# A change to a kernel

A Trainium2 kernel in Tile. Each change is traced through the code before it is run; then its result is given, and at the end why.

## The inputs

From the reference program:

~~~python
D_MODEL = 1024
BATCH = 1
SEQ = 256
DEPTH = 2
GRID_W = 64
CTX_LEN = 256
NA_HEADS = 8
NA_HEAD_DIM = 64
NA_KH = 8
NA_KW = 16
NA_W = NA_HEADS * NA_HEAD_DIM
MLA_HEADS = 8
MLA_NOPE = 64
MLA_ROPE = 32
MLA_V = 64
MLA_Q_LORA = 256
MLA_KV_LORA = 128
MLA_OUT_W = MLA_HEADS * MLA_V
ROPE_THETA = 10000.0
Q_BLOCK = 128
MIX_W = NA_W + MLA_OUT_W
IN_COLS = 3 * NA_W + MLA_Q_LORA + MLA_KV_LORA + MLA_ROPE
SPLITS = [NA_W, 2 * NA_W, 3 * NA_W, 3 * NA_W + MLA_Q_LORA, 3 * NA_W + MLA_Q_LORA + MLA_KV_LORA]
POOL_WINDOWS = (2, 4, 8, 16)
POOL_GROUPS = len(POOL_WINDOWS)
POOL_GROUP = D_MODEL // POOL_GROUPS
FFN_DIM = 2816
N_EXPERTS = 8
TOP_K = 2
EXPERT_DIM = 3584
N_ATTN_LAYERS = (DEPTH + 1) // 2
N_POOL_LAYERS = DEPTH // 2
DEEPNORM_ALPHA = (2 * DEPTH) ** 0.25
DEEPNORM_BETA = (8 * DEPTH) ** -0.25
LN_EPS = 1e-5
RMS_EPS = 1e-6
kernel_name = 'hybrid_na_mla_pool_moe_trunk'
_drawn_inputs = setup_inputs
def setup_inputs(seed: int = 0) -> dict:
    key = jax.random.key(seed)
    ks = iter(jax.random.split(key, 40))
    def nrm(shape, scale):
        return jax.random.normal(next(ks), shape, jnp.float32) * scale
    D = D_MODEL
    beta = DEEPNORM_BETA
    return {
        'x': nrm((BATCH, SEQ, D), 1.0),
        'c': nrm((BATCH, D), 1.0),
        'ctx': nrm((BATCH, CTX_LEN, D), 1.0),
        'c_ctx': nrm((D,), 1.0),
        'mod_w': nrm((DEPTH, D, 6 * D), D ** -0.5),
        'mod_b': nrm((DEPTH, 6 * D), 0.02),
        'ln1_g': 1.0 + nrm((DEPTH, D), 0.02),
        'ln1_b': nrm((DEPTH, D), 0.02),
        'ln2_g': 1.0 + nrm((DEPTH, D), 0.02),
        'ln2_b': nrm((DEPTH, D), 0.02),
        'attn_w_in': nrm((N_ATTN_LAYERS, D, IN_COLS), D ** -0.5),
        'na_rel_bias': nrm((N_ATTN_LAYERS, NA_HEADS, 2 * NA_KH - 1, 2 * NA_KW - 1), 0.5),
        'mla_q_norm': 1.0 + nrm((N_ATTN_LAYERS, MLA_Q_LORA), 0.02),
        'mla_w_q_up': nrm((N_ATTN_LAYERS, MLA_Q_LORA, MLA_HEADS * (MLA_NOPE + MLA_ROPE)), MLA_Q_LORA ** -0.5),
        'mla_kv_norm': 1.0 + nrm((N_ATTN_LAYERS, MLA_KV_LORA), 0.02),
        'mla_w_kv_up': nrm((N_ATTN_LAYERS, MLA_KV_LORA, MLA_HEADS * (MLA_NOPE + MLA_V)), MLA_KV_LORA ** -0.5),
        'attn_w_out': nrm((N_ATTN_LAYERS, MIX_W, D), MIX_W ** -0.5 * beta),
        'ffn_w_gate': nrm((N_ATTN_LAYERS, D, FFN_DIM), D ** -0.5),
        'ffn_w_up': nrm((N_ATTN_LAYERS, D, FFN_DIM), D ** -0.5),
        'ffn_w_down': nrm((N_ATTN_LAYERS, FFN_DIM, D), FFN_DIM ** -0.5 * beta),
        'pool_w': nrm((N_POOL_LAYERS, POOL_GROUPS, POOL_GROUP, POOL_GROUP), POOL_GROUP ** -0.5 * beta),
        'pool_scale': 1.0 + nrm((N_POOL_LAYERS, D), 0.02),
        'moe_router': nrm((N_POOL_LAYERS, D, N_EXPERTS), D ** -0.5),
        'moe_w_gate': nrm((N_POOL_LAYERS, N_EXPERTS, D, EXPERT_DIM), D ** -0.5),
        'moe_w_up': nrm((N_POOL_LAYERS, N_EXPERTS, D, EXPERT_DIM), D ** -0.5),
        'moe_w_down': nrm((N_POOL_LAYERS, N_EXPERTS, EXPERT_DIM, D), EXPERT_DIM ** -0.5 * beta),
    }
def setup_inputs(seed=0):
    import zlib
    import numpy as np
    out = dict(_drawn_inputs(seed))
    spreads = {}
    factors = {'na_rel_bias': 4.786, 'mla_q_norm': 8.0, 'mla_kv_norm': 8.0, 'pool_scale': 23.898}
    for name, (base, spread) in spreads.items():
        noise = np.random.default_rng([zlib.crc32(name.encode()), seed]).standard_normal(out[name].shape)
        drawn = base * np.exp(spread * noise) if base else spread * noise
        out[name] = __import__('jax').numpy.asarray(drawn.astype(out[name].dtype))
    for name, factor in factors.items():
        out[name] = (out[name] * factor).astype(out[name].dtype)
    return out
~~~

## The kernel

This version passes the check below. Parts that the changes do not touch are left out, as marked.

~~~python
from contextlib import ExitStack
import numpy as np
import concourse.bass as bass
import concourse.tile as tile
from concourse import mybir
F32 = mybir.dt.float32
F32R = mybir.dt.float32r
I32 = mybir.dt.int32
AF = mybir.ActivationFunctionType
OP = mybir.AluOpType
AX = mybir.AxisListType
PSUM = bass.MemoryType.PSUM
SP = mybir.EngineType.SP
PE = mybir.EngineType.PE
P = 128
D = 1024
KB = D // P
S = 256
# ... lines 19 to 78 left out
        self.tiles, self.m = tiles, m
# ... lines 80 to 83 left out
class Trunk:
    def __init__(self, tc, I, out, dbg=None):
        self.tc, self.nc, self.I, self.out, self.dbg = tc, tc.nc, I, out, dbg or {}
# ... lines 87 to 90 left out
        return self.psp.tile([P, 512], F32, name=name, bufs=1 if name == "o" else 3)
    def acc(self):
        return self.psa.tile([P, 512], F32, name="acc")
# ... lines 94 to 97 left out
        return pool.tile([P, 2048], F32, name="wt")
# ... lines 99 to 106 left out
    def rsqrt(self, v, n):
# ... lines 108 to 112 left out
        V.tensor_scalar(y.bitcast(I32), i, -1.0, float(0x5f3759df), op0=OP.mult, op1=OP.add)
        for _ in range(3):
            V.tensor_mul(t, y, y)
            V.scalar_tensor_tensor(t, t, -0.5, v, op0=OP.mult, op1=OP.mult)
            V.scalar_tensor_tensor(y, t, 1.5, y, op0=OP.add, op1=OP.mult)
        return y
    def split(self, hi, lo, src, eng=None):
        nc = self.nc
        nc.scalar.copy(hi, src)
        return (eng or nc.vector).tensor_sub(lo, src, hi.bitcast(F32))
    def mm3(self, out, lh, ll, rh, rl, start, stop):
        nc = self.nc
        nc.tensor.matmul(out, lh, rh, start=start, stop=False, skip_group_check=True)
        nc.tensor.matmul(out, lh, rl, start=False, stop=False, skip_group_check=True)
        return nc.tensor.matmul(out, ll, rh, start=False, stop=stop, skip_group_check=True)
    def transposes(self, dst, srcs, copy, pool=None):
        nc = self.nc
        t = (pool or self.ps)()
        for j, s in enumerate(srcs):
            nc.tensor.transpose(t[0:s.shape[1], j * P:(j + 1) * P], s, self.ident)
        copy(dst, t)
    def new_stats(self):
        return self.sm.tile([P, NT, 2], F32, name="bmv")
    def rstd(self, mv):
# ... lines 137 to 141 left out
        V.scalar_tensor_tensor(nb, mv[:, :, 0], -1.0, r, op0=OP.mult, op1=OP.mult)
# ... lines 143 to 150 left out
    def build(self):
        tc, nc, I = self.tc, self.nc, self.I
        with ExitStack() as st:
# ... lines 154 to 167 left out
            self.ident = cst[:, C_ID:C_ID + P]
# ... lines 169 to 176 left out
    def columns(self, dst, vecs):
        n = dst.shape[1]
        row = self.const.tile([n, P], F32, name=f"row{n}")
        at = 0
# ... lines 181 to 185 left out
        self.nc.tensor.transpose(t[:, 0:n], row, self.ident[0:n, 0:n])
        self.nc.vector.tensor_copy(dst, t[:, 0:n])
    def vectors(self):
        nc, I = self.nc, self.I
# ... lines 190 to 199 left out
        nc, I = self.nc, self.I
# ... lines 201 to 211 left out
    def mod_tile(self, w):
# ... lines 213 to 215 left out
        raw = self.mp.tile([P, 512], F32, name="raw")
        nc.scalar.copy(raw, t)
        return raw
    def mod_sums(self, t, w):
        for k in range(8):
            q = k % 4
            self.nc.tensor.matmul(t[q * 32:q * 32 + 32], self.cS[:, k], w[k], start=(k < 4), stop=(k >= 4),
                                  skip_group_check=True)
    def mod_cols(self, raw, dst, bias):
        nc = self.nc
        t = self.ps()
        for j in range(4):
            nc.tensor.matmul(t[:, 2 * j:2 * j + 2], raw[:, j * P:(j + 1) * P], self.cst[:, C_SELT:C_SELT + 2],
                             start=(j == 0), stop=True, skip_group_check=True)
        nc.vector.tensor_add(dst, t[:, 0:8].rearrange("p (j v) -> p j v", v=2), bias[:, :, None].to_broadcast([P, 4, 2]))
    def mod_issue(self, layer, n, finish, pool=None, on_pe=False):
        nc, I = self.nc, self.I
# ... lines 233 to 236 left out
        acc = None if on_pe else self.mp.tile([P, 512], F32, name="raw")
        job = self.mod_parts(w, mb, acc, finish)
# ... lines 239 to 242 left out
    def mod_parts(self, w, mb, acc, finish):
        nc = self.nc
        if acc is None:
            t = self.ps()
            self.mod_sums(t, w)
            acc = self.mp.tile([P, 512], F32, name="raw")
            nc.vector.tensor_add(acc, t, mb)
            yield
            finish(acc, None, self.four)
            return
        for k in range(8):
            nc.vector.scalar_tensor_tensor(acc, w[k], self.ccol[:, k:k + 1], mb if k == 0 else acc, op0=OP.mult, op1=OP.add)
            if k % 2:
                yield
        finish(acc, self.mod_bank, self.ones)
# ... lines 258 to 266 left out
    def sum_rows(self, dst):
        def finish(acc, bank, rows):
            nc = self.nc
            t = self.ps(bank)
            nc.tensor.matmul(t, rows, acc, start=True, stop=True)
            nc.scalar.copy(dst, t)
        return finish
    def sum_cols(self, dst):
        def finish(acc, bank, rows):
            nc = self.nc
            t = self.ps(bank)
            for j in range(4):
                nc.tensor.matmul(t[:, j:j + 1], acc[:, j * P:(j + 1) * P], rows[:, 0:1], start=(j == 0), stop=True,
                                 skip_group_check=True)
            nc.vector.tensor_copy(dst, t[:, 0:4])
        return finish
    def layer0_attention(self):
        tc, nc, I = self.tc, self.nc, self.I
# ... lines 285 to 287 left out
        with ExitStack() as st:
# ... lines 289 to 307 left out
            def turn_x(x, c0, k2s, copy):
                for k2 in k2s:
                    self.transposes(xT[:, 2 * k2:2 * k2 + 2, c0:c0 + S], [x[:, tt, (2 * k2 + u) * P:(2 * k2 + u + 1) * P] for u in range(2) for tt in range(2)],
                                    lambda d, t: copy(d, t.rearrange("p (u q) -> p u q", u=2)))
            turn_x(xl, 0, range(4), nc.scalar.copy)
# ... lines 313 to 321 left out
            def modulated(half):
                for k in range(half * 4, half * 4 + 4):
                    h = tmp.tile([P, 512], F32, name="sc", bufs=4)
                    nc.vector.tensor_scalar(h[:, 0:S], xT[:, k, 0:S], mcol[:, 1, k, 0:1], mcol[:, 0, k, 0:1], op0=OP.mult, op1=OP.add)
# ... lines 326 to 351 left out
            outs = [(tt, self.acc(), 0 if tt < 2 else 256) for tt in range(4)]
# ... lines 353 to 362 left out
            for tt, t, c0 in outs:
                nc.scalar.copy(lat[:, tt, c0:416], t[:, c0:416])
# ... lines 365 to 368 left out
            junk = tmp.tile([P, S], F32, name="sc", bufs=4)
# ... lines 370 to 373 left out
            nc.vector.tensor_scalar(ss[:, 0:2], ss[:, 0:2], 1.0 / 256, RMS_EPS, op0=OP.mult, op1=OP.add)
            nc.vector.tensor_scalar(ss[:, 2:6], ss[:, 2:6], 1.0 / 128, RMS_EPS, op0=OP.mult, op1=OP.add)
            rs = self.rsqrt(ss, 6)
            for tt in range(4):
                if tt < 2:
                    nc.vector.tensor_scalar(lat[:, tt, 0:256], lat[:, tt, 0:256], rs[:, tt:tt + 1], None, op0=OP.mult)
                nc.vector.tensor_scalar(lat[:, tt, 256:384], lat[:, tt, 256:384], rs[:, 2 + tt:3 + tt], None, op0=OP.mult)
# ... lines 381 to 404 left out
            qcT = ap.tile([P, 2, S], F32, name="qcT")
            kvT = ap.tile([P, 512], F32, name="kvT")
            KT = ap.tile([96, 8, 512], F32, name="t16")
            QT = ap.tile([96, 8, S], F32, name="o8")
            def latents():
                for b in range(2):
                    self.transposes(qcT[:, b], [lat[:, tt, b * P:(b + 1) * P] for tt in range(2)],
                                    lambda d, t: nc.vector.tensor_scalar(d, t[:, 0:S], self.vcol[:, 48 + b:49 + b], None, op0=OP.mult))
                self.transposes(kvT, [lat[:, tt, 256:384] for tt in range(4)],
                                lambda d, t: nc.vector.tensor_scalar(d, t, self.vcol[:, 50:51], None, op0=OP.mult))
            def latent_keys():
                krT = tmp.tile([32, 512], F32, name="sc", bufs=4)
                self.transposes(krT, [lat[:, tt, 384:416] for tt in range(4)], lambda d, t: nc.vector.tensor_copy(d, t[0:32]))
                for h in range(8):
                    nc.gpsimd.tensor_copy(KT[64:96, h], krT)
                for h2 in range(4):
                    t = self.ps()
                    for u in range(2):
                        nc.tensor.matmul(t[u * 64:u * 64 + 64], wkv[:, 2 * h2 + u, 0:64], kvT, start=True, stop=True,
                                         skip_group_check=True)
                    for u in range(2):
                        nc.scalar.copy(KT[0:64, 2 * h2 + u], t[u * 64:u * 64 + 64])
            qn2 = ap.tile([P, 2048], F32, name="va")
            def latent_queries(tt):
                qn = qn2[:, tt * 1024:tt * 1024 + 768].rearrange("p (h f) -> p h f", f=96)
                for g in range(2):
                    t = self.ps()
                    for b in range(2):
                        nc.tensor.matmul(t[:, 0:384], qcT[:, b, tt * P:(tt + 1) * P], wq[:, b, g * 384:(g + 1) * 384],
                                         start=(b == 0), stop=(b == 1))
                    nc.scalar.copy(qn[:, g * 4:g * 4 + 4], t[:, 0:384].rearrange("p (h f) -> p h f", f=96))
                rope(qn[:, :, 64:96], tt, 8)
                return qn
            def turn_queries(qn, tt):
                for g in range(2):
                    self.transposes(QT[:, g * 4:g * 4 + 4, tt * P:(tt + 1) * P], [qn[:, g * 4 + j] for j in range(4)],
                                    lambda d, t: nc.scalar.copy(d, t[0:96].rearrange("p (h q) -> p h q", h=4)))
            qaT = ap.tile([P, 4, S], F32, name="qaT")
            kaT = ap.tile([P, 4, 512], F32, name="kaT")
            for j in range(4):
                t = self.ps()
                transposed(w, j, t, S)
                nc.vector.tensor_scalar(qaT[:, j], t[:, 0:S], 0.125, None, op0=OP.mult)
                if j == 0:
                    next_mod()
                if j == 2:
                    latents()
            w = wn
            wv = self.stream_rows(w_in[:, :, 1024:1536])
            next_mod()
            qns = []
            for j in range(4):
                t = self.ps()
                transposed(w, j, t, 512)
                nc.scalar.copy(kaT[:, j], t)
                if j < 2:
                    qns.append(latent_queries(j))
                if j == 1:
                    latent_keys()
                    next_mod()
                if j > 1:
                    turn_queries(qns[j - 2], j - 2)
            rb = I["na_rel_bias"]
            brev = [self.stream_slot()[:, 0:1536] for _ in range(2)]
            for rr in range(2):
                for h in range(8):
                    nc.sync.dma_start(brev[h // 4][rr * 64:rr * 64 + 64, (h % 4) * 384:(h % 4 + 1) * 384].rearrange("p (a b) -> p a b", a=6),
                                      bass.AP(tensor=rb.tensor, offset=rb.offset + h * 465 + (5 - rr) * 31 - 48,
                                              ap=[[1, 64], [31, 6], [1, 64]]))
            next_mod()
            va = ap.tile([P, 4, 512], F32, name="va")
            bias = ap.tile([P, 3200], F32, name="lw")[:, 0:3072].rearrange("p (h a b) -> p h a b", h=8, a=6)
            mask = self.cst[:, C_MASK:C_MASK + 64]
            bflat = bias.rearrange("p h a b -> p (h a) b")
            def bias_block(j):
                t = self.ps()
                nc.tensor.matmul(t, self.cst[:, C_REV:C_REV + P], brev[j // 3][:, (j % 3) * 512:(j % 3 + 1) * 512], start=True, stop=True)
                nc.vector.tensor_add(bflat[:, j * 8:j * 8 + 8], t.rearrange("p (a b) -> p a b", a=8),
                                     mask[:, None, :].to_broadcast([P, 8, 64]))
            self.rotate_o = False
# ... lines 485 to 491 stand in the diff
                    blk, u, qt = units[i + n]
                    h = (blk % 4) * 2 + u
                    qs = slice(qt * P, (qt + 1) * P)
                    if blk < 4:
                        nc.tensor.matmul(s_ps[n], qaT[u * 64:u * 64 + 64, blk, qs], kaT[u * 64:u * 64 + 64, blk], start=True, stop=False,
                                         skip_group_check=True)
                    else:
                        nc.tensor.matmul(s_ps[n], QT[:, h, qs], KT[:, h], start=True, stop=True)
                for n in range(2):
                    blk, u, qt = units[i + n]
                    if blk < 4:
                        nc.tensor.matmul(s_ps[n][:, 0:S], self.ident,
                                         bias[:, (blk % 4) * 2 + u, 2 - 2 * qt:6 - 2 * qt].rearrange("p a b -> p (a b)"),
                                         start=False, stop=True, skip_group_check=True)
                for n in range(2):
                    softmax(i + n, s_ps[n])
            def softmax(i, s_ps):
                blk, u, qt = units[i]
                h = (blk % 4) * 2 + u
                nmax = self.sm.tile([P, 1], F32, name="nmax", bufs=4)
                sc = tmp.tile([P, 512], F32, name="sc", bufs=4)
                scale = 1.0
                nc.vector.reduce_max(nmax, s_ps, axis=AX.X, negate=True)
                if blk >= 4:
                    scale = MLA_SCALE
                    nc.vector.tensor_scalar(nmax, nmax, scale, None, op0=OP.mult)
# ... lines 518 to 531 stand in the diff
                for kt in range(4):
                    for u in range(2):
                        h = (blk % 4) * 2 + u
                        nc.tensor.matmul(o_ps[u * 64:u * 64 + 64, 0:S], v[:, kt, h * 64:h * 64 + 64], PTs[blk, u][:, kt],
                                         start=(kt == 0), stop=(kt == 3), skip_group_check=True)
                self.split(oH[:, blk], oL[:, blk], o_ps[:, 0:S])
            def out_stream(half):
                hs = slice(half * 512, (half + 1) * 512)
                for b in (4, 0):
                    w = self.stream(w_out[:, b:b + 4, hs])
                    nc.gpsimd.tensor_mul(w, w, g1[:, None, hs].to_broadcast([P, 4, 512]))
                    ws[half, b] = w
            def out_split(half, blk, hl, eng=None):
                self.split(hl[:, 0], hl[:, 1], ws[half, blk // 4 * 4][:, blk % 4], eng)
                wp[half, blk] = hl
            def project(half, n):
                blk = blocks[n]
                w = wp[half, blk]
                for tt in range(2):
                    self.mm3(y_ps[tt][half], oH[:, blk, tt * P:(tt + 1) * P], oL[:, blk, tt * P:(tt + 1) * P], w[:, 0], w[:, 1],
                             n == 0, n == KB - 1)
            outs = [(tt, self.acc(), 0) for tt in range(4)]
            def meanwhile(k2):
                if k2 in (1, 2):
                    scores(2 * k2 - 2)
                if k2 > 1:
                    next_mod()
            natural(wv, 512, outs, meanwhile)
            for tt, t, _ in outs:
                nc.scalar.copy(va[:, tt], t)
            vm = e8k(0)
            oH = e8k(1, F32R).rearrange("p a (b q) -> p (a b) q", q=S)
            oL = e8k(2, F32R).rearrange("p a (b q) -> p (a b) q", q=S)
            for tt in range(4):
                t = self.acc()
                nc.tensor.matmul(t, kvT[:, tt * P:(tt + 1) * P], wkv[:, :, 64:128], start=True, stop=True)
                nc.scalar.copy(vm[:, tt], t)
            y_ps = [[self.acc()] for tt in range(2)]
            out_stream(0)
            later, w0 = [], e8k(3, F32R)
            for i, (blk, u, qt) in enumerate(units):
                if i in (8, 16, 26):
                    self.mod_finish(int(i < 26), "o")
                    if mods:
                        self.mod_issue(*mods.pop(0))
                if i in (2, 4, 6, 8, 10, 12):
                    bias_block(i // 2 - 1)
                if i % 2 == 0 and i + 4 < len(units):
                    scores(i + 4)
                turn(i)
                if i % 4 == 0 and i:
                    values(units[i - 1][0])
                if i % 4 == 2:
                    if i > 4:
                        project(0, i // 4 - 1)
                    out_split(0, blk, w0[:, 2 * (i // 4 % 2):2 * (i // 4 % 2) + 2])
                if i == 16:
                    out_stream(1)
                if i == 19:
                    places = [ap.tile([P, 8, 512], F32R, name="t16"), ap.tile([P, 4, 512], F32R, name="o8"), e8k(0, F32R)]
                    later = [t[:, 2 * j:2 * j + 2] for t in places for j in range(t.shape[1] // 2)]
                if i > 20 and later:
                    out_split(1, blocks[8 - len(later)], later.pop(0), nc.gpsimd)
            self.ffn_first = self.ffn_load(0)
            self.ffn_parts = []
            for w in self.ffn_first[:2]:
                t = self.stream_slot().bitcast(F32R).rearrange("p (i k f) -> p i k f", i=2, k=KB)
                self.split(t[:, 0], t[:, 1], w[:, :, 0:P])
                self.ffn_parts.append((t[:, 0], t[:, 1]))
            self.pe_order = ExitStack()
            self.pe_order.enter_context(tc.manual_schedule(engines={PE}))
            values(blocks[-1])
            project(0, KB - 1)
            for tt in range(2):
                y_ps[tt].append(self.acc())
            for n in range(KB):
                project(1, n)
            t = self.ps("o")
            for i in range(4):
                nc.tensor.matmul(t, self.ones, self.cst[:, 0:512], start=True, stop=True)
# ... lines 612 to 615 left out
            for tt in range(2):
                nc.vector.tensor_scalar(xl[:, tt, 0:512], xl[:, tt, 0:512], mv[:, tt, 0:1], r[:, tt:tt + 1], op0=OP.subtract, op1=OP.mult)
# ... lines 618 to 627 left out
        I, f0 = self.I, c * 256
# ... lines 629 to 648 left out
    def ffn_back(self, a, wd, accs, first, last, tmp, eng, bufs=12):
# ... lines 650 to 657 left out
    def dense_chunk(self, hT, wg, wu, wd, bws, accs, first, last, tmp):
        nc = self.nc
        for j, bw in enumerate(bws):
            t = self.ps()
            for w, c0 in ((wg, 0), (wu, S)):
                for k in range(KB):
                    nc.tensor.matmul(t[0:bw, c0:c0 + S], w[k][:, j * P:j * P + bw], hT[k],
                                     start=(k == 0), stop=(k == KB - 1), skip_group_check=True)
# ... lines 666 to 672 left out
    def residual_stats(self, x, y, alpha=ALPHA, order=((0, 0), (0, 1), (1, 0), (1, 1))):
# ... lines 674 to 676 left out
        for tt, h in order:
# ... lines 678 to 680 left out
            else:
                nc.vector.scalar_tensor_tensor(z, z, alpha, y(tt, h), op0=OP.mult, op1=OP.add)
# ... lines 683 to 686 left out
    def layer0_ffn_and_rest(self, xn1):
        tc, nc, I = self.tc, self.nc, self.I
        with ExitStack() as st0:
# ... lines 690 to 694 left out
            with ExitStack() as st:
# ... lines 696 to 705 left out
                for k2 in range(4):
                    for j, (u, tt) in enumerate((u, tt) for u in range(2) for tt in range(2)):
                        nc.tensor.transpose(zp[k2][:, j * P:(j + 1) * P], xn1[:, tt, (2 * k2 + u) * P:(2 * k2 + u + 1) * P], self.ident)
                zs = {}
                def modulated(k2, u, on_vector):
# ... lines 711 to 714 left out
                    if on_vector:
                        nc.vector.tensor_scalar(d, t, self.ab[:, 0, k:k + 1], self.ab[:, 1, k:k + 1], op0=OP.mult, op1=OP.add)
                    else:
                        nc.scalar.activation(d, t, AF.Identity, bias=self.ab[:, 1, k:k + 1], scale=self.ab[:, 0, k:k + 1])
                def hi(k2):
                    nc.scalar.copy(h2H[:, 2 * k2:2 * k2 + 2], zs[k2].rearrange("p (u q) -> p u q", u=2))
# ... lines 721 to 741 left out
                nc.gpsimd.tensor_scalar(self.four, self.ones, self.cst[:, C_SELT:C_SELT + 1], None, op0=OP.mult)
# ... lines 743 to 748 left out
                def between(c):
# ... lines 750 to 761 left out
                    if c == 5:
                        self.vcol2 = fp.tile([P, 32], F32, name="vcol2")
                        t = self.ps()
                        nc.tensor.transpose(t[:, 0:32], self.vrow2, self.ident[0:32, 0:32])
# ... lines 766 to 797 left out
                accs = [[self.acc() for h in range(2)] for tt in range(2)]
# ... lines 799 to 801 left out
                def back(j, a, wd, m):
                    end = self.ffn_back(a, wd[:, m], accs, j in (0, LASTC), j in (LASTC - 1, NJ - 1), tmp, None)
                    if j == LASTC - 1:
                        for h in range(2):
                            hs = slice(h * 512, (h + 1) * 512)
                            for tt in range(2):
                                z = tmp.tile([P, 512], F32, name="z", bufs=2)
                                nc.vector.tensor_mul(z, accs[tt][h], self.g2[:, hs])
                                nc.vector.scalar_tensor_tensor(x[:, tt, hs], x[:, tt, hs], ALPHA, z, op0=OP.mult, op1=OP.add)
# ... lines 811 to 856 left out
                def norm(mv, r, nb):
                    for tt in range(2):
                        nc.vector.tensor_scalar(x[:, tt, hf(0)], x[:, tt, hf(0)], mv[:, tt, 0:1], r[:, tt:tt + 1], op0=OP.subtract, op1=OP.mult)
                        nc.scalar.activation(x[:, tt, hf(1)], x[:, tt, hf(1)], AF.Identity, bias=nb[:, tt:tt + 1], scale=r[:, tt:tt + 1])
                yp = [[self.acc() for h in range(2)] for tt in range(2)]
                m2.append(sums(1))
                norm(mv, r, nb)
                for h in range(2):
                    for tt in range(2):
                        nc.tensor.matmul(yp[tt][h], alpha, rows["b"][:, hf(h)], start=True, stop=False, skip_group_check=True)
                mixT = fp.tile([P, KB, S], F32, name="hT")
                A = self.A
                for c2 in range(KB // 2):
                    t = self.ps()
                    for u in range(2):
                        c = 2 * c2 + u
                        cs = slice(c * P, (c + 1) * P)
                        nc.tensor.matmul(t[:, u * S:(u + 1) * S], x[:, 0, cs], A[:, 0, c // 2], start=True, stop=False, skip_group_check=True)
                        nc.tensor.matmul(t[:, u * S + 120:(u + 1) * S], x[:, 1, cs], A[:, 1, c // 2, 120:S], start=False, stop=True,
                                         skip_group_check=True)
                    for u in range(2):
                        c = 2 * c2 + u
                        nc.vector.scalar_tensor_tensor(mixT[:, c], t[:, u * S:(u + 1) * S], self.ab1[:, 0, c:c + 1], m2[c // 4][:, c % 4],
                                                       op0=OP.mult, op1=OP.add)
# ... lines 881 to 884 left out
                def mix(h, tt):
                    for gg in range(2):
                        g = 2 * h + gg
                        for b in range(2):
                            nc.tensor.matmul(yp[tt][h][:, gg * S:(gg + 1) * S], mixT[:, 2 * g + b, tt * P:(tt + 1) * P], self.pw[:, g, b],
                                             start=False, stop=(b == 1), skip_group_check=True)
# ... lines 891 to 908 left out
        nc, I = self.nc, self.I
# ... lines 910 to 928 left out
    def to_h3(self, dst, src, k, eng=None):
        if eng:
            eng.tensor_scalar(dst, src, self.ab2[:, 0, k:k + 1], self.ab2[:, 1, k:k + 1], op0=OP.mult, op1=OP.add)
            return
        self.nc.scalar.activation(dst, src, AF.Identity, bias=self.ab2[:, 1, k:k + 1], scale=self.ab2[:, 0, k:k + 1])
    def moe(self, xn, g2b, head, order_of_pe, order_of_all):
        tc, nc, I = self.tc, self.nc, self.I
# ... lines 936 to 966 left out
        for k2 in range(4):
            for j, (u, tt) in enumerate((u, tt) for u in range(2) for tt in range(2)):
                nc.tensor.transpose(zp[k2][:, j * P:(j + 1) * P], xn[:, tt, (2 * k2 + u) * P:(2 * k2 + u + 1) * P], self.ident)
# ... lines 970 to 973 left out
        hi = lambda k2: nc.scalar.copy(hdp(k2)[0], zv(k2))
# ... lines 975 to 992 left out
        part = self.acc()
        V.memset(part[:, 0:S], 0.0)
        for k in range(KB):
            q = k % 4
            nc.tensor.matmul(part[q * 32:q * 32 + E, 0:S], self.rt[:, k], zs[k // 2][:, (k % 2) * S:(k % 2 + 1) * S], start=(k < 4), stop=(k >= 4),
                             skip_group_check=True)
# ... lines 999 to 1001 left out
        t = self.acc()
        for tt in range(2):
            nc.tensor.matmul(t[:, tt * E:(tt + 1) * E], ps8[:, tt], cst[:, C_SUM8:C_SUM8 + E], start=True, stop=True,
                             skip_group_check=True)
# ... lines 1006 to 1032 left out
        t = self.acc()
        nc.tensor.matmul(t[:, 0:8], ones, sel[:, 0], start=True, stop=False, skip_group_check=True)
        nc.tensor.matmul(t[:, 0:8], ones, sel[:, 1], start=False, stop=True, skip_group_check=True)
        tp = self.acc()
        nc.tensor.matmul(tp[:, 0:8], cst[:, C_TRI:C_TRI + P], sel[:, 0], start=True, stop=True, skip_group_check=True)
        nc.tensor.matmul(tp[:, 8:16], cst[:, C_TRI:C_TRI + P], sel[:, 1], start=True, stop=False, skip_group_check=True)
        nc.tensor.matmul(tp[:, 8:16], ones, sel[:, 0], start=False, stop=True, skip_group_check=True)
# ... lines 1040 to 1044 left out
        V.scalar_tensor_tensor(key, cnt, 8.0, e8, op0=OP.mult, op1=OP.add)
# ... lines 1046 to 1058 left out
        V.scalar_tensor_tensor(p1, pos, 1.0, sel, op0=OP.add, op1=OP.mult)
# ... lines 1060 to 1084 left out
        def leftover():
# ... lines 1086 to 1090 left out
            V.tensor_scalar(cntr, cntr, 0.125, None, op0=OP.mult)
# ... lines 1092 to 1131 left out
        def gather(pr, which):
# ... lines 1133 to 1140 left out
            for k2 in range(KB // 2):
                t = self.ps()
                for u in range(2):
                    for tt in range(2):
                        nc.tensor.matmul(t[:, u * W:(u + 1) * W], xn[:, tt, (2 * k2 + u) * P:(2 * k2 + u + 1) * P], sl[:, tt, a:b],
                                         start=(tt == 0), stop=(tt == 1), skip_group_check=True)
# ... lines 1147 to 1155 left out
        def scatter_side(pi, pr):
            pr.sg = gat.tile([P, 2, NT, P], F32, name="sgT")
            pr.packs = []
            for n, members in enumerate(PACKS[pi]):
# ... lines 1160 to 1163 left out
                for tt in range(2):
                    g1h = tmp.tile([P, P], F32, name="g1h", bufs=1)
                    o = 0
                    for i in members:
                        r, off, M, _ = pr.info[i]
                        V.tensor_scalar(g1h[:, o:o + M], iota[:, off:off + M], pos_r[:, tt, r:r + 1],
                                        gate_r[:, tt, r:r + 1], op0=OP.is_equal, op1=OP.mult)
                        o += M
                    nc.tensor.transpose(t[0:rows, tt * P:(tt + 1) * P], g1h[:, 0:rows], self.ident)
# ... lines 1173 to 1200 left out
        def finish_last(i):
# ... lines 1202 to 1210 left out
            if n == 0:
                self.rotate_o = False
                pr.ts = [[self.acc(), self.acc()], [self.acc(), self.ps("o")]]
                for tt in range(2):
                    for h in range(2):
                        nc.tensor.matmul(pr.ts[tt][h], self.ident, ymoe[:, tt, h * 512:(h + 1) * 512], start=True, stop=False)
# ... lines 1217 to 1258 left out
        def spread(j):
            spreads.append(t := self.acc())
            g = gat.tile([P, NT, 224], F32, name="sl")[:, :, 0:P]
            for tt in range(2):
                V.tensor_copy(g[:, tt].rearrange("p (e f) -> p e f", e=2), gate[:, tt, 2 * j:2 * j + 2, None].to_broadcast([P, 2, HEAD]))
                nc.tensor.matmul(t[:, tt * P:(tt + 1) * P], g[:, tt], self.ident, start=True, stop=True, skip_group_check=True)
# ... lines 1265 to 1282 left out
        accs = [[self.acc() for h in range(2)] for tt in range(2)]
# ... lines 1284 to 1291 left out
        def residual():
            for tt in range(2):
                for h in range(2):
# ... lines 1295 to 1297 left out
                    V.scalar_tensor_tensor(ymoe[:, tt, hs], y, ALPHA, ymoe[:, tt, hs], op0=OP.mult, op1=OP.add)
                    V.scalar_tensor_tensor(ymoe[:, tt, hs], r_b[:, hs], ALPHA, ymoe[:, tt, hs], op0=OP.mult, op1=OP.add)
# ... lines 1300 to 1305 left out
        for n, (pi, c, r, i) in enumerate(steps):
# ... lines 1307 to 1313 left out
            if c == 0:
                pr.dacc[i] = [self.acc() for _ in range(2 if pr.info[i][2] == P else 1)]
# ... lines 1316 to 1336 left out
        for tt in range(2):
            for h in range(2):
                nc.scalar.copy(ymoe[:, tt, h * 512:(h + 1) * 512], ts[tt][h])
# ... lines 1340 to 1343 left out
        with tc.If(flag != 0):
            with tc.For_i(0, E, 1) as e:
# ... lines 1346 to 1348 left out
                accs = [[self.acc() for h in range(2)] for tt in range(2)]
                for c in range(NC):
                    self.dense_chunk(h3T, *chunk_load(e, c), block(c), accs, c == 0, c == NC - 1, tmp)
                for tt in range(2):
                    for h in range(2):
                        hs = slice(h * 512, (h + 1) * 512)
                        y = tmp.tile([P, 512], F32, name="a")
                        V.scalar_tensor_tensor(y, accs[tt][h], exg[:, tt, 0:1], g2b[:, hs], op0=OP.mult, op1=OP.mult)
# ... lines 1357 to 1365 left out
    def last_norm(self, y, sts, rows):
# ... lines 1367 to 1369 left out
        z = self.spool.tile([P, 2048], F32, name="wt").rearrange("p (t d) -> p t d", t=NT)
# ... lines 1371 to 1374 left out
        for tt in (1, 0):
            for h in (1, 0):
                hs = slice(h * 512, (h + 1) * 512)
                o = z[:, tt, hs]
                if tt + h < 2:
                    V.scalar_tensor_tensor(o, y[tt][h], mv[:, tt, 0:1], g[:, hs], op0=OP.subtract, op1=OP.mult)
                    V.scalar_tensor_tensor(o, o, r[:, tt:tt + 1], b[:, hs], op0=OP.mult, op1=OP.add)
# ... lines 1382 to 1387 left out
    def unit_front(self, xg, xp, M, wg, wu, bws, tmp):
# ... lines 1389 to 1406 left out
        for k in range(KB):
            for i, w in enumerate((wg, wu)):
                for q, (f0, f1) in enumerate(cols):
                    b = i * 64 + q * M
                    nc.tensor.matmul(t[b:b + M, 0:f1 - f0], xg[:, k], w[k][:, f0:f1],
                                     start=(k == 0), stop=(k == KB - 1), skip_group_check=True)
# ... lines 1413 to 1418 left out
    def unit_turn(self, a, M, bws, tmp):
        nc = self.nc
        t = self.ps()
        if M == P:
            aL = tmp.tile([P, 4, P], F32R, name="aT")
            aH = tmp.tile([P, 4, P], F32R, name="aH", bufs=1)
            for b, bw in enumerate(bws):
                nc.tensor.transpose(t[0:bw, b * P:(b + 1) * P], a[:, b * P:b * P + bw], self.ident)
# ... lines 1427 to 1434 left out
        for b in range(nb):
            bw = short if b == nb - 1 else P
            nc.tensor.transpose(t[0:bw, b * 64:(b + 1) * 64], a[0:64, b * P:b * P + bw], self.ident[0:64, 0:64])
        if short < P:
            nc.vector.tensor_copy(aT[:, 0:nb - 1, 0:64], t[:, 0:(nb - 1) * 64].rearrange("p (b q) -> p b q", q=64))
            f = 0
            if M == 32:
                f = M
                nc.tensor.transpose(t[:, nb * 64:nb * 64 + M], a[0:M, P:2 * P], self.ident[0:M, 0:M])
# ... lines 1444 to 1448 left out
    def unit_back(self, aT, M, wd, bws, dacc, first, last, tmp):
# ... lines 1450 to 1462 left out
        for j, bw in enumerate(bws):
            q, b = j // nb, j % nb
            for q2 in range(nd):
                nc.tensor.matmul(dacc[0][q2 * M:(q2 + 1) * M, 0:Dn], aT[0:bw, b, q * M:(q + 1) * M],
                                 wd[j][0:bw, q2 * Dn:(q2 + 1) * Dn],
                                 start=(first and j == 0), stop=(last and j == 3), skip_group_check=True)
# ... lines 1469 to 1486 left out
~~~

## The check

Each version is built for the chip and then run in the instruction-level simulator with its race detector on. The run must end, and the outputs must be finite and agree with the reference within bounds. A version can fail by a data race, a semaphore race, a deadlock, NaN or inf, wrong values, a read of memory that it has not written, or a refusal by the build. The simulator fills memory that was never written with NaN and refuses most reads of bytes that still belong to an earlier tile. Tile gives a tile its slot at its first write; tiles of one tag take their slots in the order in which the code first writes them, while other ready work may be reordered; a deadlock over slots is found when the kernel is built. The race detector takes semaphore waits and drains, with what follows from them, as order. Queue order serves between TensorE's matmuls and transposes, except in the row-tile case below; on another engine it does not order a compute instruction's write after an earlier compute instruction's read, whatever the distance. It also counts as data races, when nothing orders them, two engines on one PSUM bank and 32-partition quadrant, reads included; two matmuls from different row tiles of one tiling mode into one bank and quadrant; and two Pool instructions in which different Q7 cores both read or both write the same 16 partitions, the cores being counted from each operand's start partition. A wait on an engine's compute instruction covers its earlier compute instructions. Most reads of SBUF or PSUM bytes last written under another tensor's name are refused, padding included.

## Change 1, to the kernel above

~~~diff
--- before.py
+++ after.py
@@ -485,7 +485,8 @@
             w_out = I["attn_w_out"][0].rearrange("(k p) f -> p k f", p=P)
             blocks = (4, 5, 6, 7, 0, 1, 2, 3)
             units = [(blk, u, qt) for blk in blocks for qt in range(2) for u in range(2)]
-            scs, PTs, ws, wp = {}, {}, {}, {}
+            scs, dens, PTs, ws, wp = {}, {}, {}, {}, {}
+            dgs = ap.tile([P, 4, P], F32, name="qcT")
             def scores(i):
                 s_ps = [self.ps() for _ in range(2)]
                 for n in range(2):
@@ -518,14 +519,19 @@
                 den = self.sm.tile([P, 1], F32, name="den", bufs=4)
                 nc.scalar.activation(sc, s_ps, AF.Exp, bias=nmax, scale=scale, accum_out=den)
                 nc.vector.reciprocal(den, den)
-                nc.vector.tensor_scalar(sc, sc, den, None, op0=OP.mult)
+                dens[i] = den
                 scs[i] = sc
             def turn(i):
                 blk, u, qt = units[i]
                 if (blk, u) not in PTs:
                     PTs[blk, u] = tmp.tile([P, 4, S], F32, name="PT", bufs=5)
-                self.transposes(PTs[blk, u][:, :, qt * P:(qt + 1) * P], [scs[i][:, kt * P:(kt + 1) * P] for kt in range(4)],
-                                lambda d, t: nc.scalar.copy(d, t.rearrange("p (k q) -> p k q", k=4)), self.acc)
+                dg = dgs[:, i % 4]
+                nc.vector.tensor_scalar(dg, self.ident, dens[i], None, op0=OP.mult)
+                t = self.acc()
+                for kt in range(4):
+                    nc.tensor.matmul(t[:, kt * P:(kt + 1) * P], scs[i][:, kt * P:(kt + 1) * P], dg, start=True, stop=True,
+                                     skip_group_check=True)
+                nc.scalar.copy(PTs[blk, u][:, :, qt * P:(qt + 1) * P], t.rearrange("p (k q) -> p k q", k=4))
             def values(blk):
                 o_ps = self.ps("o")
                 v = va if blk < 4 else vm
~~~

### Trace

1. The diff, hunk by hunk.
- Hunk 1: adds the dict `dens` and the SBUF tile `dgs = ap.tile([P, 4, P], F32, name="qcT")`, 2 KiB per partition, under the tag of `qcT` in pool `ap`.
- Hunk 2, `softmax`: removes the VectorE multiply `sc *= den` and stores `den` (tag "den", bufs=4) in `dens[i]`.
- Hunk 2, `turn`: replaces `self.transposes` with a VectorE write of `dg = dgs[:, i % 4]` from `self.ident` and `dens[i]`, four matmuls into one `self.acc()` bank, and the same ScalarE copy into `PTs`.

2. Arithmetic. The Trainium skill, "TensorE: Matmul & The Clock Gate", gives a matmul as the transposed stationary operand times the moving one. Here lhsT is `scs[i][:, kt*P:(kt+1)*P]`, shape [query 128, key 128], and rhs is `dg` = diag(1/den), shape [query, query]. Then out[key, q] = sum over p of sc[p, key]·dg[p, q] = sc[q, key]/den[q]. The old code computed the same quantity as a normalise followed by a transpose. With the maximum subtracted, den lies between about 1 and 512, so the reciprocal is finite. The off-diagonal terms are finite exponentials times zero and add nothing. The values differ only by fp32 matmul rounding.

3. Four `start=True` matmuls in one bank. They write columns 0:128, 128:256, 256:384 and 384:512, on all 128 partitions. Does a later start damage an earlier block? The Trainium skill, "PSUM — Partial Sum Buffer", states that the first-matmul flag clears the written-bits of the bank and leaves the data. Its warning concerns a group that accumulates afterwards. Each of these groups is one matmul with `start=True, stop=True`, so nothing accumulates. All 512 columns are written before `nc.scalar.copy` reads `t`. All four matmuls use 128 rows, so no row tiles differ. `turn` takes one `acc` tile per call, as the old `self.transposes(..., self.acc)` did, which leaves PSUM pressure unchanged.

4. Operand legality. `tensor_scalar(dg, self.ident, dens[i], None, op0=OP.mult)` has an fp32 SBUF input [128,128], a [128,1] fp32 pointer scalar and an SBUF output, all starting at partition 0. The matmul reads two fp32 SBUF operands and writes 128 fp32 columns of PSUM, inside one bank. Each operand suits its engine.

5. The tag "qcT". `qcT` is [P, 2, 256] fp32 = 2048 bytes, and `dgs` is [P, 4, 128] fp32 = 2048 bytes, so the slot does not grow. The `bufs` of `ap` is in lines left out; one slot is the worst case. Can `dgs` get the slot? Its first write is in `turn(0)`. The readers of `qcT` are the matmuls in `latent_queries(j)`, called for `j < 2` in the `kaT` loop. They need `qcT`, `wq` and a `ps` slot, and all stand earlier in the code than any `turn`. None depends on `dgs`, so the release comes and `dgs` takes the slot.

6. Written before read under the name `dgs`. `turn(0)` writes quarter 0 and its matmuls read only quarter 0. `turn(3)` uses quarter 3, `turn(4)` returns to quarter 0, and `turn(31)` uses 31 % 4 = 3. Every read of `dg` follows a full write of that quarter in the same call. The rewrite in `turn(4)` comes after TensorE's reads in `turn(0)`, a cross-engine write-after-read on one tile, for which Tile tracks the dependency and emits the wait. No `turn` call lies inside the later `manual_schedule` region.

7. Lifetime of `den`. Before the change its last reader was the multiply inside `softmax(i)`. Now its last reader is the `dg` write in `turn(i)`. The tag has 4 slots. The code order is:
- `meanwhile(1)` calls `scores(0)`, which writes den 0 and 1; `meanwhile(2)` calls `scores(2)`, which writes den 2 and 3. The body of `natural` is left out; these two calls are what supply `scs[0..3]`. All four slots are then full.
- i = 0: `scores(4)` is traced before `turn(0)` and asks for den 4 and 5, so six are wanted against four slots.
- i = 14: `scores(18)` precedes `turn(14)`, and den 14 to 19 are wanted.
- i = 26: `scores(30)` is the last call, since 28 + 4 < 32 fails. From there `turn` only drains.

Does the activation that first writes den 4 wait on something that waits on it?

8. Test of the cycle. `softmax` already takes `sc` with `bufs=4`, and `scs[i]` is read last by TensorE in `turn(i)`. The same activation writes both `sc` and `den`: `nc.scalar.activation(sc, s_ps, AF.Exp, bias=nmax, scale=scale, accum_out=den)`. So activation 4 needs an `sc` slot, freed by the matmuls of `turn(0)`, and a `den` slot, freed by the `dg` write of `turn(0)`. Those matmuls read `dg`, so den 0 is free before sc 0 is. The `den` wait is therefore implied by the `sc` wait.

What does the `dg` write of `turn(0)` need? It needs the reciprocal of den 0, `self.ident` and the "qcT" slot from step 5. None depends on unit 4. On VectorE the traced order is `reduce_max` 4, the `nmax` scale, `reciprocal` 4, the same for unit 5, then `dg` 0. `reciprocal` 4 is not ready until activation 4 runs, while `dg` 0 is ready, and Tile may move ready work ahead. The first-write order holds inside each tag: den 0, 1, 2, … and one `dgs` tile. The `nmax` slots are freed by activations 0 to 3, which wait on nothing new. The two `ps` banks of `scores(4)` are held until the matmuls of `turn(0)` and `turn(1)` finish, and those draw from `self.acc`, a separate pool. The dependency graph has no cycle.

9. Removed multiply and its waits. It ordered `sc` after the reciprocal and gave TensorE a VectorE wait. Now TensorE reads `sc` directly after the ScalarE activation and `dg` after VectorE; both are tile dependencies that Tile covers. On VectorE, `reciprocal(den, den)` followed by the pointer-scalar read of `den` is a same-engine read-after-write. The Trainium skill, "VectorE: DVE Perf Modes", warns that this is stale without a semaphore. It is a tracked read-after-write on the tile `den`, so Tile emits that wait. Readers of the PSUM tiles are unchanged: ScalarE alone reads `t`, after the fourth matmul.

10. Weighing. No fault is certain. The riskiest new access is the late read of `dens[i]` in `turn(i)`, with six tiles wanted in four slots. The activation line that writes `sc` and `den` together closes it, because the `den` slot is always free before the `sc` slot. The remaining risk is a slot deadlock at build from the longer chain through VectorE, then a tolerance miss from matmul rounding. The forecast is that the version passes.

Verdict before the run: it passes the check (chance of passing: 82 in 100).

### Result

The version passed the check. It also gave the right result on a Trainium2 chip.

## Why change 1 passed

A near version deadlocked:

~~~text
DeadlockException: Deadlock detected!
Tile sc_1144 (needed by I-1148, InstActivation from kernel.py::520) is waiting for a slot of tag 'sc' (without tag= or offset=, a tile's tag is its name) of pool 'atmp' (bufs=4); all of that tag's slots are held by sc_1006, sc_1014, sc_958, sc_966.
Tile raw_1312 (needed by I-1313, InstTensorScalarPtr from kernel.py::254) is waiting for a slot of tag 'raw' (without tag= or offset=, a tile's tag is its name) of pool 'mp0' (bufs=2); all of that tag's slots are held by raw_1029, raw_1074.
[cut]
~~~

From that version to this one:

~~~diff
--- before.py
+++ after.py
@@ -486,5 +486,5 @@
             blocks = (4, 5, 6, 7, 0, 1, 2, 3)
             units = [(blk, u, qt) for blk in blocks for qt in range(2) for u in range(2)]
-            scs, PTs, ws, wp = {}, {}, {}, {}
+            scs, dens, PTs, ws, wp = {}, {}, {}, {}, {}
             dgs = ap.tile([P, 4, P], F32, name="qcT")
             def scores(i):
@@ -520,5 +520,5 @@
                 nc.scalar.activation(sc, s_ps, AF.Exp, bias=nmax, scale=scale, accum_out=den)
                 nc.vector.reciprocal(den, den)
-                nc.vector.tensor_scalar(dgs[:, i % 4], self.ident, den, None, op0=OP.mult)
+                dens[i] = den
                 scs[i] = sc
             def turn(i):
@@ -526,7 +526,9 @@
                 if (blk, u) not in PTs:
                     PTs[blk, u] = tmp.tile([P, 4, S], F32, name="PT", bufs=5)
+                dg = dgs[:, i % 4]
+                nc.vector.tensor_scalar(dg, self.ident, dens[i], None, op0=OP.mult)
                 t = self.acc()
                 for kt in range(4):
-                    nc.tensor.matmul(t[:, kt * P:(kt + 1) * P], scs[i][:, kt * P:(kt + 1) * P], dgs[:, i % 4], start=True, stop=True,
+                    nc.tensor.matmul(t[:, kt * P:(kt + 1) * P], scs[i][:, kt * P:(kt + 1) * P], dg, start=True, stop=True,
                                      skip_group_check=True)
                 nc.scalar.copy(PTs[blk, u][:, :, qt * P:(qt + 1) * P], t.rearrange("p (k q) -> p k q", k=4))
~~~

The weak place is where the diagonal is written relative to the four `sc` slots. The loop traces `scores(i + 4)` before `turn(i)`, so `softmax(4)` is traced before `turn(0)`, and both use quarter 4 % 4 = 0 of `dgs`.

The near version wrote `dgs[:, i % 4]` inside `softmax`. By Tile's dependency rule, a read waits for the write traced before it, so the matmuls of `turn(0)` waited for the write in `softmax(4)`. That write needs den 4, from the activation that also first writes the fifth `sc` tile. A slot frees only when the matmuls of a `turn` finish, and `turn(0)` and `turn(1)` waited on units 4 and 5, while `turn(2)` and `turn(3)`, traced after `scores(6)`, waited on units 6 and 7, so none of the four slots could free. The message states the slot half: `sc_1144`, needed by the activation I-1148, waits while four `sc` tiles hold all `bufs=4` slots. It does not name the unit, which is likely 4. The `raw` wait is likely downstream. The deadlock was found at build, so no program resulted.

This version writes `dg` in `turn(i)` from `dens[i]`, directly before its readers. `turn(0)` then needs den 0 and nothing from unit 4, and each `den` slot frees before the matching `sc` slot. The passing kernel was protected because `turn(i)` read only `scs[i]` and `self.ident`.

The trace in hindsight. The forecast was right. Step 8 decided it: the `dg` write of `turn(0)` depends on nothing from unit 4, and the `den` wait is implied by the `sc` wait. Step 6 supplied the other half, each quarter being written in the call that reads it. Step 5 rested on the left-out `bufs` of `ap` and took one slot as the worst case. Step 7 rested on the left-out body of `natural`, and step 8 took the pool of `self.ps` from a partly printed method. The result settles both doubts of step 10: the build found no slot deadlock, and the values stayed within bounds.

To carry over. When a value made in a stage traced several units ahead goes into a ring indexed `i % n` inside one tile, check in traced order which write each later read depends on, and whether that write needs a slot the read must free. When a last reader moves later, compare the tiles wanted with the `bufs` of the tag.
